# A change to a kernel

A Trainium2 kernel in raw Bass. Each change is traced through the code before it is run; then its result is given, and at the end why.

## The inputs

From the reference program:

~~~python
D_MODEL = 1024
BATCH = 1
SEQ = 256
DEPTH = 2
CTX_LEN = 256
GRID_W = 64
N_MOD = 9
EPS = 1e-6
D_FF = 256 * (-(-(8 * D_MODEL // 3) // 256))
SSD_HEAD_DIM = 64
SSD_HEADS = D_MODEL // SSD_HEAD_DIM
SSD_INNER = SSD_HEADS * SSD_HEAD_DIM
SSD_GROUPS = 2
SSD_STATE = 128
SSD_CONV = 5
SSD_CHUNK = 128
CONV_DIM = SSD_INNER + 2 * SSD_GROUPS * SSD_STATE
POOL_WINDOWS = (2, 4, 8, 16)
N_POOL = len(POOL_WINDOWS)
POOL_WIDTH = D_MODEL
POOL_GROUP = POOL_WIDTH // N_POOL
MIX_A_WIDTH = SSD_INNER + POOL_WIDTH
IN_A = SSD_INNER + CONV_DIM + 2 * SSD_HEADS + POOL_WIDTH
NA_HEAD_DIM = 64
NA_HEADS = D_MODEL // NA_HEAD_DIM
NA_WIDTH = NA_HEADS * NA_HEAD_DIM
WIN_ROWS = 8
WIN_COLS = 16
COL_BLOCK = 16
COL_BAND = COL_BLOCK + WIN_COLS
N_EVEN = (DEPTH + 1) // 2
N_ODD = DEPTH // 2
kernel_name = 'hybrid_ssd_pool_natten_macaron_dit'
_drawn_inputs = setup_inputs
def setup_inputs(seed: int = 0) -> dict:
    key = jax.random.key(seed)
    ks = jax.random.split(key, 26)
    f32 = jnp.float32
    D = D_MODEL
    def nrm(k, shape, scale):
        return jax.random.normal(k, shape, f32) * scale
    dt0 = jnp.exp(jax.random.uniform(ks[14], (N_EVEN, 2, SSD_HEADS), f32, math.log(1e-3), math.log(1e-1)))
    return {
        'x': nrm(ks[0], (BATCH, SEQ, D), 1.0),
        'c': nrm(ks[1], (BATCH, D), 1.0),
        'ctx': nrm(ks[2], (BATCH, CTX_LEN, D), 1.0),
        'c_ctx': nrm(ks[3], (D,), 1.0),
        'ada_w': nrm(ks[4], (DEPTH, D, N_MOD * D), D ** -0.5),
        'ada_b': nrm(ks[5], (DEPTH, N_MOD * D), 0.02),
        'norm_g': 1.0 + nrm(ks[6], (DEPTH, 3, D), 0.1),
        'ffn_w1': nrm(ks[7], (DEPTH, 2, D, D_FF), D ** -0.5),
        'ffn_w3': nrm(ks[8], (DEPTH, 2, D, D_FF), D ** -0.5),
        'ffn_w2': nrm(ks[9], (DEPTH, 2, D_FF, D), D_FF ** -0.5),
        'ssd_in_w': nrm(ks[10], (N_EVEN, D, IN_A), D ** -0.5),
        'ssd_conv_w': nrm(ks[11], (N_EVEN, SSD_CONV, CONV_DIM), SSD_CONV ** -0.5),
        'ssd_conv_b': nrm(ks[12], (N_EVEN, CONV_DIM), 0.02),
        'ssd_dt_bias': dt0 + jnp.log(-jnp.expm1(-dt0)),
        'ssd_a_log': jnp.log(jax.random.uniform(ks[13], (N_EVEN, 2, SSD_HEADS), f32, 1.0, 16.0)),
        'ssd_d': 1.0 + nrm(ks[15], (N_EVEN, SSD_HEADS), 0.1),
        'ssd_norm_g': 1.0 + nrm(ks[16], (N_EVEN, SSD_INNER), 0.1),
        'pool_w': nrm(ks[17], (N_EVEN, N_POOL, POOL_GROUP, POOL_GROUP), POOL_GROUP ** -0.5),
        'pool_scale': 1.0 + nrm(ks[18], (N_EVEN, POOL_WIDTH), 0.1),
        'mix_a_out_w': nrm(ks[19], (N_EVEN, MIX_A_WIDTH, D), MIX_A_WIDTH ** -0.5),
        'na_qkv_w': nrm(ks[20], (N_ODD, D, 3 * NA_WIDTH), D ** -0.5),
        'na_rpb': nrm(ks[21], (N_ODD, NA_HEADS, 2 * WIN_ROWS - 1, 2 * WIN_COLS - 1), 0.2),
        'na_out_w': nrm(ks[22], (N_ODD, NA_WIDTH, D), NA_WIDTH ** -0.5),
        'final_norm_g': 1.0 + nrm(ks[23], (D,), 0.1),
    }
def setup_inputs(seed=0):
    import zlib
    import numpy as np
    out = dict(_drawn_inputs(seed))
    spreads = {}
    factors = {'ssd_conv_b': 7.458, 'ssd_d': 8.0, 'na_rpb': 5.56}
    for name, (base, spread) in spreads.items():
        noise = np.random.default_rng([zlib.crc32(name.encode()), seed]).standard_normal(out[name].shape)
        drawn = base * np.exp(spread * noise) if base else spread * noise
        out[name] = __import__('jax').numpy.asarray(drawn.astype(out[name].dtype))
    for name, factor in factors.items():
        out[name] = (out[name] * factor).astype(out[name].dtype)
    return out
~~~

## The kernel

This version passes the check below. Parts that the changes do not touch are left out, as marked.

~~~python
from contextlib import ExitStack
import concourse.bass as bass
import concourse.mybir as mybir
from concourse.alu_op_type import AluOpType as ALU
import numpy as np
F32, F32R = mybir.dt.float32, mybir.dt.float32r
ACT = mybir.ActivationFunctionType
AX_X = mybir.AxisListType.X
ds = bass.ds
P = 128
D = 1024
KT = D // P
LAT, CTX = 256, 256
TOK = LAT + CTX
# ... lines 15 to 19 left out
PAN = 4
LAG = 3
PANEL = 8 * P
HEADS = 16
HD = 64
# ... lines 25 to 44 left out
class Stage:
    def __init__(self, name, kind, iters, tokens=TOK, norm=None, arg=None, ada=0, ada_iters=0):
        self.name, self.kind, self.iters, self.tokens, self.norm, self.arg = name, kind, iters, tokens, norm, arg
        self.ada, self.ada_iters = ada, ada_iters
        if kind == "up":
            self.panels = [(0, 0, 8, 0, 0, 0, 0), (1, 0, 8, 0, 0, 1, 0), (0, 0, 8, P, 1, 0, 0), (1, 0, 8, P, 1, 1, 0)]
            self.outs = 2
        elif kind == "down":
            self.panels = [(s, k, n, 0, o, 0, 11 * s + k) for o in range(2) for s in range(2)
                           for k, n in ((0, 6), (6, 5))]
            self.outs = 2
        elif kind == "mix":
            self.panels = [(s, 0, 8, P * o, o, 0, 8 * s) for s in (1, 0) for o in range(2)]
            self.outs = 2
        else:
            self.panels = [(o // 2, 0, 8, P * (o % 2), o, 0, 0) for o in range(4)]
            self.outs = 4
# ... lines 62 to 69 left out
STAGES = [
    Stage("ffn0_up", "up", 11, norm=0, arg=(0, 0), ada=4, ada_iters=11), Stage("ffn0_down", "down", 4, arg=(0, 0)),
    Stage("xbc", "lin", 3, norm=1, arg=1024), Stage("pool_in", "lin", 2, arg=2592), Stage("z", "lin", 2, arg=0),
    Stage("mix_out", "mix", 4),
    Stage("ffn1_up", "up", 11, norm=2, arg=(0, 1), ada=16, ada_iters=11), Stage("ffn1_down", "down", 4, arg=(0, 1)),
    Stage("ffn2_up", "up", 11, norm=3, arg=(1, 0), ada=27, ada_iters=9), Stage("ffn2_down", "down", 4, arg=(1, 0)),
    Stage("k", "lin", 2, norm=4, arg=1024), Stage("v", "lin", 2, arg=2048), Stage("q", "lin", 2, tokens=LAT, arg=0),
    Stage("na_out", "lin", 2, tokens=LAT, arg=0),
    Stage("ffn3_up", "up", 11, tokens=LAT, norm=5, arg=(1, 1)), Stage("ffn3_down", "down", 4, tokens=LAT, arg=(1, 1)),
]
RUN = STAGES
_p = _o = _g = _u = 0
for _i, _s in enumerate(STAGES):
    _s.index, _s.panel0, _s.out0, _s.group0, _s.up0 = _i, _p, _o, _g, _u
    _s.bank0 = 4 * (_i % 2)
    _p += len(_s.panels) * _s.iters
    _o += _s.outs * _s.iters
    _g += _s.groups * _s.iters
    _u += _s.outs * _s.iters if _s.kind == "up" else 0
BY = {s.name: s for s in STAGES}
UPDATES = [s for s in STAGES if s.kind in ("down", "mix") or s.name == "na_out"]
for _i, _s in enumerate(UPDATES):
# ... lines 92 to 95 left out
def build(nc, x, ctx_in, vec_in, const_in, inv_in, ada_w, w1, w3, w2, in_w, pool_w, mix_w, qkv_w, rpb, na_w, out):
    ctx = ExitStack()
    with ctx:
        base = [16512]
        def at(name, shape, dt=F32, offset=None):
# ... lines 101 to 103 left out
            if offset is None:
# ... lines 105 to 131 left out
        ones = at("ones", [P, P])
        tmp = [at(f"tmp{i}", [P, TOK]) for i in range(2)]
        ssq = at("ssq", [P, TOK])
# ... lines 135 to 177 left out
        vt_all = at("vt_all", [P, KT, TOK], offset=g_at + 4096 * f)
# ... lines 179 to 181 left out
        v_tok = at("v_tok", [P, 4, D], offset=g_at + 10240 * f)
# ... lines 183 to 192 left out
        ps = [ctx.enter_context(nc.psum_tensor(f"bank{i}", [P, 512], F32)) for i in range(8)]
        ada_bank, stat_bank = ps[6], ps[7]
# ... lines 195 to 202 left out
        out_taken = sem("out_taken")
        silu_done, g_hi_done, g_ready = sem("silu_done"), sem("g_hi_done"), sem("g_ready")
        square_done, ssq_added = sem("square_done"), sem("ssq_added")
        stat_done, var_done, root_done = sem("stat_done"), sem("var_done"), sem("root_done")
# ... lines 207 to 231 left out
        vt_mm, vt_done = sem("vt_mm"), sem("vt_done")
# ... lines 233 to 242 left out
        def output(S, i, o):
            return i * S.outs + (S.out0 + o)
# ... lines 245 to 247 left out
        def walk(eng, step):
            def iteration(S, i, first):
                for j in range(len(S.panels)):
                    q = j - LAG
                    if q >= 0:
                        R, ri = S, i
                    elif not first:
                        R, ri, q = S, i - 1, len(S.panels) + q
                    else:
                        R = RUN[S.index - 1] if S.index else None
                        ri, q = (R.iters - 1, len(R.panels) + q) if R else (0, 0)
                    o = R.closes(q) if R else None
                    step(S, i, j, (R, ri, o) if o is not None else None, first)
            for S in RUN:
                iteration(S, 0, True)
                cuts = [1, S.iters] if not 0 < S.ada_iters < S.iters else [1, S.ada_iters, S.ada_iters + 1, S.iters]
# ... lines 264 to 270 left out
            last = RUN[-1]
            for q in range(LAG):
                o = last.closes(len(last.panels) - LAG + q)
                step(None, 0, q, (last, last.iters - 1, o) if o is not None else None, True)
# ... lines 275 to 280 left out
        def silu_first(S, j, first):
            return S is not None and S.kind == "up" and S.tokens == LAT and j == 0 and not first
# ... lines 283 to 286 left out
        def _(sp):
# ... lines 288 to 309 left out
            def group_loads(S, i, group, before, bi):
                for s in range(2):
                    if before is not None:
# ... lines 313 to 317 left out
            def stage_loads(S, i, first):
                for group in range(S.groups):
                    if first and group == 0:
                        B = RUN[S.index - 1] if S.index else None
# ... lines 322 to 324 left out
            for S in RUN:
# ... lines 326 to 336 left out
                if S.iters <= 2:
                    for i in range(1, S.iters):
                        stage_loads(S, i, False)
                else:
                    with sp.Fori(1, S.iters) as i:
# ... lines 342 to 347 left out
        def _(pool):
# ... lines 349 to 367 left out
            pool.sem_inc(mu_ready, 2)
# ... lines 369 to 386 left out
            pool.wait_ge(panel_used, BY["mix_out"].panel0 + PAN)
# ... lines 388 to 401 left out
            if len(RUN) > BY["ffn1_up"].index:
                pool.wait_ge(out_taken, BY["ffn1_up"].out0 + PAN)
                with pool.Fori(16, 18) as b:
                    ada_quarters(0, b, b * 4)
                with pool.Fori(0, 9 if len(RUN) <= BY["ffn2_up"].index else 18) as b:
                    ada_quarters(1, b, b * 4 + 18 * 4)
            if len(RUN) > BY["na_out"].index:
                pool.wait_ge(panel_used, BY["k"].panel0 + PAN)
# ... lines 410 to 420 left out
                pool.wait_ge(out_taken, BY["na_out"].out0 + PAN)
                pool.wait_ge(panel_used, BY["na_out"].panel0 + PAN)
                pool.wait_ge(vt_done, 8)
                def stage_qk(t, b):
                    if not (isinstance(t, int) and t < 2):
# ... lines 426 to 430 left out
                def staging(t, b, more):
# ... lines 432 to 434 left out
                    nc.gpsimd.tensor_copy(v_s[:], v_tok[:, :, ds(t * P, P)]).then_inc(v_staged, 1)
# ... lines 436 to 438 left out
        def _(pe):
            pe.sem_inc(panel_used, PAN)
            pe.sem_inc(qk_mm, 1)
            pe.sem_inc(pv_mm, 2)
            pe.sem_inc(pt_mm, 4)
            pe.sem_inc(ada_summed, ADA_FIRST)
            def run_panel(S, i, j, first):
                slot, _, nk, _, o, part, k0 = S.panels[j]
                gp = panel(S, i, j)
                N = S.tokens
                acts = (g_hi, g_lo) if S.kind == "down" else (h_hi, h_lo)
                if S.opens(j) and part == 0:
                    pe.wait_ge(out_taken, output(S, i, o) - S.outs + (1 + PAN))
                pe.wait_ge(lo_done, gp + (1 + PAN))
                dst = bank(S, j)[:, 0:N]
                ends = S.closes(j) is not None or S.kind == "up"
                for k in range(nk):
# ... lines 456 to 460 left out
                    a_hi, a_lo = acts[0][:, gk % KT if S.kind == "mix" else gk, 0:N], \
                        acts[1][:, gk % KT if S.kind == "mix" else gk, 0:N]
                    if first and o == 0 and part == 0 or (first and S.kind == "mix"):
                        if S.kind == "down":
                            pe.wait_ge(g_ready, RUN[S.index - 1].up0 + gk + 2)
# ... lines 466 to 472 left out
                    mm = pe.matmul(dst, w_lo, a_hi, start=False, stop=stop)
                mm.then_inc(panel_used, 1)
            def run_after_norm(S):
                N = S.tokens
                for low in (False, True):
                    for j in range(LAG):
                        if not low:
                            if S.opens(j) and S.panels[j][5] == 0:
                                pe.wait_ge(out_taken, output(S, 0, S.panels[j][4]) - S.outs + (1 + PAN))
                            pe.wait_ge(lo_done, panel(S, 0, j) + (1 + PAN))
                        dst = bank(S, j)[:, 0:N]
                        for k in range(KT):
                            w_hi, w_lo = pan_hi[j % PAN][:, k, :], pan_lo[j % PAN][:, k, :]
                            if low:
                                pe.wait_ge(h_ready, KT * S.norm + k + 1)
                                mm = pe.matmul(dst, w_hi, h_lo[:, k, 0:N], start=False, stop=k == KT - 1)
                            else:
                                pe.wait_ge(h_hi_done, KT * S.norm + k + 1)
                                pe.matmul(dst, w_hi, h_hi[:, k, 0:N], start=k == 0, stop=False)
                                pe.matmul(dst, w_lo, h_hi[:, k, 0:N], start=False, stop=False)
                        if low:
                            mm.then_inc(panel_used, 1)
            def ada_sum(b):
                pe.wait_ge(ada_step, b * 16 + (16 + 8))
                pe.wait_ge(mods_done, b + 1)
                for ct in range(4):
                    for v in range(2):
                        mm = pe.matmul(ada_bank[:, 2 * ct + v:2 * ct + v + 1], ada_acc[:, v, ct * P:(ct + 1) * P],
# ... lines 501 to 508 stand in the diff
                    dst = ps[7][:, c * 32:c * 32 + 32]
                    for k in range(KT):
                        a_hi, a_lo = h_hi[:, k, c * P:(c + 1) * P], h_lo[:, k, c * P:(c + 1) * P]
                        pe.matmul(dst, a_hi, dt_hi[:, k, :], start=k == 0, stop=False)
                        pe.matmul(dst, a_hi, dt_lo[:, k, :], start=False, stop=False)
                        mm = pe.matmul(dst, a_lo, dt_hi[:, k, :], start=False, stop=k == KT - 1)
                mm.then_inc(dt_mm, 1)
            def pool_products(g0, banks):
                if g0:
                    pe.wait_ge(pool_hi, 4)
                    pe.wait_ge(pool_lo, 4)
                for g in (g0, g0 + 1):
                    pe.wait_ge(mu_ready, 2 * g + 4)
                    for t in range(2):
                        for k in range(2):
                            mm = pe.matmul(ps[banks + 2 * (g - g0) + t][:], pool_wt[:, g, k, t * P:(t + 1) * P],
                                           mu[g // 2][:, 2 * (g % 2) + k, :], start=k == 0, stop=k == 1)
                        mm.then_inc(pool_mm, 1)
            def turn(dst, src):
                return pe.transpose(dst, src, ident[:])
            def ssd():
                pe.wait_ge(dt_vec, 1)
                pe.wait_ge(tri_loaded, 16)
                pe.wait_ge(out_taken, BY["mix_out"].out0 + PAN)
                pe.wait_ge(pool_lo, 8)
                for which in range(3):
                    for c in range(CHUNKS):
                        for d in range(2):
                            lhs = (tri[:, d, :], tri[:, 2 + d, :], ones[:])[which]
                            at0 = which * P + c * 32 + d * HEADS
                            mm = pe.matmul(ps[4][:, at0:at0 + HEADS], lhs, dta[:, c, d * HEADS:(d + 1) * HEADS],
                                           start=True, stop=True)
                mm.then_inc(sums_mm, 1)
                u = yt = 0
                for g in range(2):
                    for c in range(CHUNKS):
# ... lines 545 to 547 left out
                        for t in range(4):
                            mm = turn(ps[5 + c % 2][:, t * P:(t + 1) * P], xbc[:, 4 * g + t, c * P:(c + 1) * P])
                        mm.then_inc(xt_mm, 1)
# ... lines 551 to 554 left out
                    for c in range(CHUNKS):
                        mm = turn(ps[4][:, c * P:(c + 1) * P], xbc[:, 8 + g, c * P:(c + 1) * P])
                    mm.then_inc(bt_mm, 1)
                    for c in range(CHUNKS):
                        mm = pe.matmul(ps[7][:, c * P:(c + 1) * P], xbc[:, 8 + g, c * P:(c + 1) * P],
                                       xbc[:, 10 + g, c * P:(c + 1) * P], start=True, stop=True)
                    mm.then_inc(cb_mm, 1)
# ... lines 562 to 574 left out
                    for u in range(16 * g, 16 * g + 16):
# ... lines 576 to 579 left out
                        if n == 0:
# ... lines 581 to 583 left out
                                pe.wait_ge(y_sum, CHUNKS * g + c)
                            for d in range(2):
                                pos = ORDER[d].index(c)
                                if pos:
                                    mm = pe.matmul(ps[6 + d][:], xbc[:, 10 + g, c * P:(c + 1) * P],
                                                   states[d][:, pos - 1, :], start=True, stop=True)
                            mm.then_inc(off_mm, 1)
                    turn_y(CHUNKS * g + 3)
            def segments(u):
                pe.wait_ge(seg_ready, u + 1)
                if u > 1:
                    pe.wait_ge(decay_done, u - 1)
                pe.matmul(ps[u % 2][:], tri[:, 2 + UNITS[u][3], :], seg_rhs[u % 2][:].rearrange("p a b -> p (a b)"),
                          start=True, stop=True).then_inc(seg_mm, 1)
            def turn_y(n):
                pe.wait_ge(y_sum, n + 1)
                if n:
                    pe.wait_ge(yt_done, n)
                for t in range(4):
                    mm = turn(ps[4][:, t * P:(t + 1) * P], tmp[0][:, t * P:(t + 1) * P])
                mm.then_inc(yt_mm, 1)
            def diagonal(u, n, c):
                quad, d = n // 2, n % 2
                pe.wait_ge(weight_done, u + 1)
                for hh in range(4):
                    hx = 4 * quad + hh
                    mm = pe.matmul(ps[2 + c % 2][:, hx * HD:(hx + 1) * HD], weight[u % 2][:, hh, :],
# ... lines 611 to 624 stand in the diff
                    a, qt = n // 2, n % 2
                    pe.wait_ge(q_staged, t * 2 + 2)
                    pe.wait_ge(s_ctx, t * 4 + (n + 1))
                    pe.wait_ge(s_done, t * 4 + (n + 1))
                    pe.matmul(ps[n][:], q_s[b][a * HD:(a + 1) * HD, qt * P:(qt + 1) * P],
                              k_s[b][a * HD:(a + 1) * HD, :], start=True, stop=True).then_inc(qk_mm, 1)
                def pair(t, b, more):
                    for a in range(2):
                        pe.wait_ge(pt_act, t * 2 + (a + 1))
                        pe.wait_ge(pt_dve, t * 2 + (a + 1))
                        for qt in range(2):
                            pe.wait_ge(p_norm, t * 4 + (2 * a + qt + 1))
                            for kt in range(4):
                                dst = ps[4 + kt // 2][:, (kt % 2) * LAT + qt * P:(kt % 2) * LAT + (qt + 1) * P]
                                mm = turn(dst, score[b][:, 2 * a + qt, kt * P:(kt + 1) * P])
                        mm.then_inc(pt_mm, 1)
                        if more:
                            scores(t + 1, 1 - b, 2 * a)
                            scores(t + 1, 1 - b, 2 * a + 1)
                        pe.wait_ge(pt_act, t * 2 + (a + 2))
                        pe.wait_ge(pt_dve, t * 2 + (a + 2))
                        if a == 0:
                            pe.wait_ge(v_staged, t + 1)
                            pe.wait_ge(o_done, t + 1)
                        for kt in range(4):
                            mm = pe.matmul(ps[6][a * HD:(a + 1) * HD, 0:LAT], v_s[:, kt, a * HD:(a + 1) * HD],
                                           prob_t[a][:, kt, :], start=kt == 0, stop=kt == 3)
                        mm.then_inc(pv_mm, 1)
# ... lines 653 to 655 left out
            def ada_product(b, k):
# ... lines 657 to 659 left out
                mm = pe.matmul(ps[2 + b][0:2, :], cond[:, :, k], ada_first[:, b, k, :], start=k == 0, stop=k == KT - 1)
                if k == KT - 1:
                    mm.then_inc(rows_mm, 1)
            pe.wait_ge(x_loaded, 32)
            pe.wait_ge(const_loaded, 16)
            for t in range(KT):
                if t > 1:
                    pe.wait_ge(x_taken, t - 1)
                for c in range(4):
                    mm = turn(ps[t % 2][:, c * P:(c + 1) * P], x_in[:, c, t * P:(t + 1) * P])
                mm.then_inc(x_turned, 1)
# ... lines 671 to 674 left out
            for b in range(1, ADA_FIRST):
                for k in range(KT):
                    ada_product(b, k)
                if b == 1:
                    stat(0, TOK)
            for b in range(ADA_FIRST):
                pe.wait_ge(rows_taken, b + 1)
                for t in range(4):
                    c = 4 * b + t
                    mm = pe.transpose(ada_bank[:, 2 * c:2 * c + 2], ada_rows[:, b, t * P:(t + 1) * P], ident[0:2, 0:2])
            mm.then_inc(rows_turned, 1)
            for S in RUN:
                if S.norm:
                    stat(S.norm, LAT if S.norm == 5 else TOK)
                if S.name == "pool_in":
                    dt_products()
                if S.name == "mix_out":
                    pool_products(2, 4)
                    ssd()
                    pe.wait_ge(yt_done, 2 * CHUNKS)
                if S.name == "na_out":
                    attention()
                    pe.wait_ge(o_done, 9)
                if S.norm is not None:
                    run_after_norm(S)
                for j in range(0 if S.norm is None else LAG, len(S.panels)):
                    if S.name == "pool_in" and j == 3:
                        pe.wait_ge(dt_taken, 1)
                    run_panel(S, 0, j, True)
                    if S.kind == "mix" and j == 0:
                        pe.wait_ge(gn_added, 8)
                        pe.matmul(stat_bank[:], ones[:], ssq[:], start=True, stop=True).then_inc(gn_stat, 1)
                    if S.ada_iters and j == 3:
                        ada_sum(S.ada)
                if S.name == "ffn0_down":
                    ada_sum(15)
# ... lines 711 to 716 stand in the diff
                        for j in range(len(S.panels)):
                            run_panel(S, 1, j, False)
                        continue
                    with pe.Fori(a, b) as i:
                        for j in range(len(S.panels)):
# ... lines 722 to 729 stand in the diff
                for t in range(4):
                    mm = turn(ps[n][:, t * P:(t + 1) * P], y_out[:, 4 * half + t, c * P:(c + 1) * P])
                mm.then_inc(f_turned, 1)
        @block.scalar
        def _(act):
            act.sem_inc(conv_done, 2)
            act.sem_inc(s_ctx, 4)
            act.sem_inc(pt_act, 1)
            link = [0]
            def square(q, og, t, N):
                act.wait_ge(out_taken, og) if og is not None else act.wait_ge(x_taken, q + 1)
                act.wait_ge(ssq_added, q + 1)
                nc.scalar.activation(tmp[0][:, 0:N], trunk[:, ds(t, 1), 0:N].rearrange("p a b -> p (a b)"),
                                     ACT.Square).then_inc(square_done, 1)
            def root(n, N):
                act.wait_ge(var_done, n + 1)
                nc.scalar.activation(tmp[1][:, 0:N], tmp[0][:, 0:N], ACT.Sqrt).then_inc(root_done, 1)
            def norm(n, N, shift):
                if n:
                    root(n, N)
                for t in range(KT):
                    act.wait_ge(normed, KT * n + t + 1)
                    for v in range(N // LAT):
                        ins = nc.scalar.activation(h_hi[:, t, v * LAT:(v + 1) * LAT],
                                                   h_mid[:, t, v * LAT:(v + 1) * LAT], ACT.Identity,
                                                   bias=mods[:, shift + t, v:v + 1])
                    ins.then_inc(h_hi_done, 1)
            def tend(S, i, o):
                og = output(S, i, o)
                last = max(j for j in range(len(S.panels)) if S.panels[j][4] == o)
                N = S.tokens
                if S.kind == "up":
                    ug = i * 2 + (S.up0 + o)
                    act.wait_ge(panel_used, panel(S, i, last) + (1 + PAN))
                    act.wait_ge(out_taken, og + PAN)
                    nc.scalar.activation(tmp[0][:, 0:N], ps[S.bank0 + 2 * o][:, 0:N], ACT.Silu
                                         ).then_inc(silu_done, 1)
                    act.wait_ge(out_taken, og + (1 + PAN))
                    nc.scalar.activation(g_hi[:, ds(i * 2 + o, 1), 0:N].rearrange("p a b -> p (a b)"),
                                         tmp[1][:, 0:N], ACT.Copy).then_inc(g_hi_done, 1)
                elif S in UPDATES:
                    t = i * S.outs + o
                    square(t + KT * S.update, og + (1 + PAN), t, N)
                elif S.name == "xbc":
                    c = i * 4 + o
                    pad, acc = conv_pad[o % 2], tmp[o % 2]
                    act.wait_ge(panel_used, panel(S, i, last) + (1 + PAN))
                    act.wait_ge(conv_step, c * TAPS + TAPS)
                    nc.scalar.activation(pad[:, :, 2:2 + LAT], ps[S.bank0 + o][:].rearrange("p (s t) -> p s t", s=2),
                                         ACT.Copy).then_inc(out_taken, 1)
                    act.wait_ge(out_taken, og + (1 + PAN))
# ... lines 781 to 784 left out
                    if not (isinstance(i, int) and c == 0):
                        conv_silu(c - 1, (o - 1) % 2)
                elif S.name == "pool_in":
# ... lines 788 to 790 left out
                    nc.scalar.activation(pool_u[c % 2][:, :, PAD:PAD + LAT],
                                         ps[S.bank0 + o][:].rearrange("p (s t) -> p s t", s=2), ACT.Copy
                                         ).then_inc(out_taken, 1)
                    act.wait_ge(out_taken, og + (1 + PAN))
                    act.sem_inc(pool_in_taken, 1)
# ... lines 796 to 802 left out
            def conv_silu(c, slot):
                act.wait_ge(conv_step, c * TAPS + 3 * TAPS)
                nc.scalar.activation(xbc[:, ds(c, 1), :].rearrange("p a b -> p (a b)"), tmp[slot][:], ACT.Silu
# ... lines 806 to 811 left out
            def step(S, i, j, prior, first):
                if silu_first(S, j, first):
                    tend(*prior)
                    prior = None
                if S is not None:
# ... lines 817 to 824 left out
                if prior is not None:
                    tend(*prior)
                if first and j == LAG - 1:
                    after(RUN[S.index - 1].name if S is not None and S.index else "start" if S is not None else "end",
                          S)
                if S is not None and S.name == "z" and not first and j == PAN - 1:
                    for n in range(4):
                        pooled(n)
            def after(name, S):
# ... lines 834 to 839 left out
                if name == "z":
                    act.wait_ge(out_taken, BY["mix_out"].out0 + PAN)
# ... lines 842 to 857 left out
                    nc.scalar.activation(tmp[1][:], tmp[0][:], ACT.Sqrt).then_inc(gn_root, 1)
# ... lines 859 to 885 left out
                if S is not None and S.norm is not None:
                    norm(S.norm, S.tokens, (S.norm // 3) * 72 + 24 * (S.norm % 3))
                if name == "ffn0_down":
                    act.wait_ge(mixer_loaded, 48)
                    nc.scalar.activation(dt_hi[:], dt_raw[:], ACT.Copy).then_inc(dt_hi_done, 1)
                if name == "end":
                    root(len([s for s in UPDATES if s in RUN]), LAT)
                    for n in range(2):
                        act.wait_ge(f_turned, 2 * n + 2)
                        nc.scalar.activation(y_tok[:, n, 512:1024], ps[2 * n + 1][:], ACT.Copy
                                             ).then_inc(f_taken_act, 1)
            act.wait_ge(vec_loaded, 16)
            nc.scalar.activation(cond[:].rearrange("p a b -> p (a b)"), vec[:, 0:16], ACT.Silu).then_inc(cond_done, 1)
            for t in range(KT):
                square(t, None, t, TOK)
            root(0, TOK)
            walk(act, step)
        @block.vector
        def _(dve):
            link = [0]
            def chain(ins):
                link[0] += 1
                ins.then_inc(dve_link, 1)
                dve.wait_ge(dve_link, link[0])
            def tt(o, a, b, op):
                return nc.vector.tensor_tensor(o, a, b, op)
            nc.vector.memset(ones[:], 1.0).then_inc(ones_done, 1)
            dve.wait_ge(ones_done, 1)
            chain(nc.vector.memset(ssq[:], 0.0))
            dve.sem_inc(lo_done, PAN)
            dve.sem_inc(out_taken, PAN)
            dve.sem_inc(ssq_added, 1)
            dve.sem_inc(ada_step, 8 + 16 * ADA_FIRST)
            dve.sem_inc(g_ready, 1)
            dve.sem_inc(mods_done, 1)
            dve.sem_inc(s_done, 4)
# ... lines 922 to 927 stand in the diff
            def ada_quarter(b, q):
                dve.wait_ge(ada_loaded[q % 2], (b - ADA_FIRST) * 32 + ((q // 2) * 16 + 16))
                for kk in range(2):
                    for v in range(2):
                        n = 4 * q + 2 * kk + v
                        k = 2 * q + kk
                        dve.wait_ge(ada_step, b * 16 + (n - 2 + 1 + 8))
                        if n < 2:
                            ins = nc.vector.tensor_scalar(ada_acc[:, v, :], ada_raw[q % 2][:, kk, :],
                                                          cond[:, v, k:k + 1], None, ALU.mult)
                        else:
                            ins = nc.vector.scalar_tensor_tensor(out=ada_acc[:, v, :], in0=ada_raw[q % 2][:, kk, :],
                                                                 scalar=cond[:, v, k:k + 1], in1=ada_acc[:, v, :],
                                                                 op0=ALU.mult, op1=ALU.add)
                        ins.then_inc(ada_step, 1)
            def ada_take(b):
                dve.wait_ge(ada_summed, b + 1)
                tt(mods[:, ds(b * 4, 4), :], ada_bank[:, 0:8].rearrange("p (t v) -> p t v", v=2),
                   vec[:, ds(b * 4 + VEC["ada_b"], 4)][:, :, None].to_broadcast([P, 4, 2]), ALU.add
                   ).then_inc(mods_done, 1)
            def set_gate(l, chunk, factor):
                c0 = l * 72 + chunk * 8
                dve.wait_ge(mods_done, (c0 + 8) // 4 + 1)
                chain(nc.vector.tensor_scalar(gate[:], mods[:, c0:c0 + 8, :], factor, None, ALU.mult))
            def rstd(n, N, stat_sem, count, var_sem, root_sem):
                dve.wait_ge(stat_sem, count)
                nc.vector.tensor_scalar(tmp[0][:, 0:N], stat_bank[:, 0:N], 1.0 / D, EPS, ALU.mult, ALU.add
                                        ).then_inc(var_sem, 1)
                dve.wait_ge(root_sem, count)
                chain(nc.vector.reciprocal(ssq[:, 0:N], tmp[1][:, 0:N]))
            def norm(n, N):
# ... lines 959 to 961 left out
                V = N // LAT
# ... lines 963 to 967 left out
                if n:
                    rstd(n, N, stat_done, n + 1, var_done, root_done)
                for t in range(KT):
                    for v in range(V):
                        sl = slice(v * LAT, (v + 1) * LAT)
                        ins = nc.vector.scalar_tensor_tensor(out=h_mid[:, t, sl], in0=trunk[:, t, sl],
                                                             scalar=norm_scale[:, t, v:v + 1], in1=ssq[:, sl],
# ... lines 975 to 985 left out
                chain(nc.vector.memset(ssq[:], 0.0))
            def update(S, i, o):
                og, t = output(S, i, o), i * S.outs + o
# ... lines 989 to 995 left out
                ins.then_inc(out_taken, 1)
                add_square(t + KT * S.update, S.tokens)
            def conv(S, i, o):
                c = i * 4 + o
                pad = conv_pad[o % 2]
                acc3 = tmp[o % 2][:].rearrange("p (s t) -> p s t", s=2)
# ... lines 1002 to 1037 left out
            def ssd():
# ... lines 1039 to 1045 left out
                def offs(g, c):
# ... lines 1047 to 1050 left out
                    for d in on:
                        chain(tt(heads(tmp[on.index(d)][:]), heads(ps[6 + d][:]), by_head(exps[:, 0], c, d, g),
                                 ALU.mult))
                    if len(on) > 1:
                        chain(tt(tmp[0][:], tmp[0][:], tmp[1][:], ALU.add))
                def finish(n):
                    dve.wait_ge(diag_mm, 4 * n + 4)
                    tt(tmp[0][:], tmp[0][:], ps[2 + n % 2][:], ALU.add).then_inc(y_sum, 1)
# ... lines 1059 to 1068 left out
                def add_squares(n):
                    g, c = n // CHUNKS, n % CHUNKS
                    dve.wait_ge(gn_square, n + 1)
                    part = ssq[:, c * P:(c + 1) * P]
# ... lines 1073 to 1079 left out
                for g in range(2):
# ... lines 1081 to 1101 left out
                    for n in range(6):
# ... lines 1103 to 1109 left out
                        else:
                            dve.wait_ge(state_done, 6 * g + n)
                            chain(tt(heads(tmp[1][:]), heads(states[d][:, pos - 1, :]), by_head(exps[:, 2], c, d, g),
                                     ALU.mult))
                            tt(states[d][:, pos, :], tmp[1][:], ps[5 + n % 2][:], ALU.add).then_inc(state_done, 1)
                    for u in range(16 * g, 16 * g + 16):
                        c, n, done = u % 16 // 4, u % 4, u // 4
                        dve.wait_ge(decay_done, u + 1)
                        if u > 1:
                            dve.wait_ge(diag_mm, u - 1)
                        tt(weight[u % 2][:], decay[u % 2][:], over_heads(cb[n % 2][:, c, :]), ALU.mult
                           ).then_inc(weight_done, 1)
                        if n == 0 and c:
                            finish(done - 1)
                        if n == 0 and done > 1:
                            add_squares(done - 2)
                        if n == 1 and c:
                            skip(done - 1)
                        if n == 2:
                            offs(g, c)
                    finish(CHUNKS * g + 3)
                    skip(CHUNKS * g + 3)
                add_squares(CHUNKS * 2 - 2)
                add_squares(CHUNKS * 2 - 1)
                rstd(0, TOK, gn_stat, 1, gn_var, gn_root)
                def scaled(t):
                    g0 = VEC["gn_g"] + t
                    nc.vector.scalar_tensor_tensor(out=xbc[:, t, :], in0=xbc[:, t, :], scalar=vec[:, g0:g0 + 1],
                                                   in1=ssq[:], op0=ALU.mult, op1=ALU.mult).then_inc(y_gated, 1)
                scaled(0)
                for t in range(KT):
                    if t + 1 < KT:
                        scaled(t + 1)
                    dve.wait_ge(y_hi_done, t + 1)
# ... lines 1144 to 1153 stand in the diff
                    for n in rows:
                        dve.wait_ge(s_ctx, t * 4 + (n + 5))
                        nc.vector.scalar_tensor_tensor(
                            out=score[b][:, n, 0:LAT].rearrange("p (r c) -> p r c", r=ROWS),
                            in0=ps[n][:, 0:LAT].rearrange("p (r c) -> p r c", r=ROWS), scalar=HD ** -0.5,
                            in1=bias[:, n % 2, ds(t * 2 + a, 1), :, :].rearrange("p h r c -> p (h r) c"),
                            op0=ALU.mult, op1=ALU.add).then_inc(s_done, 1)
                    for n in rows:
                        dve.wait_ge(s_done, t * 4 + (n + 5))
                        nc.vector.reduce_max(smax[:, n, 0:1], score[b][:, n, :], AX_X).then_inc(max_found, 1)
                        dve.wait_ge(max_found, t * 4 + (n + 1))
                        nc.vector.tensor_scalar(smax[:, n, 1:2], smax[:, n, 0:1], -1.0, None, ALU.mult
                                                ).then_inc(max_done, 1)
                    for n in rows:
                        dve.wait_ge(p_done, t * 4 + (n + 1))
                        nc.vector.reciprocal(smax[:, n, 3:4], smax[:, n, 2:3]).then_inc(sum_inverted, 1)
                        dve.wait_ge(sum_inverted, t * 4 + (n + 1))
                        nc.vector.tensor_scalar(score[b][:, n, :], score[b][:, n, :], smax[:, n, 3:4], None, ALU.mult
                                                ).then_inc(p_norm, 1)
                def pair(t, b, more):
                    for a in range(2):
                        dve.wait_ge(pt_mm, t * 2 + (a + 5))
                        nc.vector.tensor_copy(prob_t[a][:, 2:4, :].rearrange("p a b -> p (a b)"), ps[5][:]
                                              ).then_inc(pt_dve, 1)
                        if more:
                            soften(t + 1, 1 - b, a)
                    dve.wait_ge(pv_mm, t * 2 + 4)
# ... lines 1181 to 1187 left out
            def tend(S, i, o):
                og = output(S, i, o)
                last = max(j for j in range(len(S.panels)) if S.panels[j][4] == o)
                if S.kind == "up":
                    ug = i * 2 + (S.up0 + o)
                    N = S.tokens
# ... lines 1194 to 1196 left out
                    tt(tmp[1][:, 0:N], tmp[0][:, 0:N], ps[S.bank0 + 2 * o + 1][:, 0:N], ALU.mult
                       ).then_inc(out_taken, 1)
                    dve.wait_ge(g_hi_done, ug + 1)
                    g_t = ds(i * 2 + o, 1)
                    tt(g_lo[:, g_t, 0:N].rearrange("p a b -> p (a b)"), tmp[1][:, 0:N],
                       g_hi[:, g_t, 0:N].bitcast(F32).rearrange("p a b -> p (a b)"), ALU.subtract
# ... lines 1203 to 1205 left out
                if S in UPDATES:
# ... lines 1207 to 1211 left out
                else:
                    if S.name == "z" and i == 0 and o == 0:
                        dve.wait_ge(mu_ready, KT + 2)
                    dst = {"z": zs, "k": kt_all, "v": vt_all, "q": qt_all}[S.name]
                    N = S.tokens
                    nc.vector.tensor_copy(dst[:, 4 * i + o, 0:N], ps[S.bank0 + o][:, 0:N]).then_inc(out_taken, 1)
            def step(S, i, j, prior, first):
                if silu_first(S, j, first):
                    tend(*prior)
                    prior = None
                if S is not None:
                    slot, k0, nk, c0, _, _, _ = S.panels[j]
                    down = S.kind == "down"
                    dve.wait_ge(hi_done, panel(S, i, j) + 1)
                    src = raw[slot][:, 0:(11 * P if down else 16 * P)].rearrange("p (k m) -> p k m", k=11 if down else 8)
                    tt(pan_lo[j % PAN][:, 0:nk, :], src[:, k0:k0 + nk, c0:c0 + P],
                       pan_hi[j % PAN][:, 0:nk, :].bitcast(F32), ALU.subtract).then_inc(lo_done, 1)
                ada = S is not None and S.ada_iters and (i < S.ada_iters if isinstance(i, int) else
                                                         S.at < S.ada_iters)
                pend = S is not None and S.ada_iters and not first and (i <= S.ada_iters if isinstance(i, int)
                                                                        else S.at <= S.ada_iters)
                if pend and j == 1:
                    ada_take(i + (S.ada - 1))
                if ada and not first and j >= 1:
                    ada_quarter(i + S.ada, j - 1)
                B = RUN[S.index - 1] if S is not None and S.index and first and j == 0 else None
                if pend and j == 0:
                    ada_quarter(i + (S.ada - 1), 3)
                elif B and B.ada_iters == B.iters:
                    ada_quarter(B.ada + B.iters - 1, 3)
                if prior is not None:
                    tend(*prior)
# ... lines 1244 to 1252 stand in the diff
            def after(name, S):
                if name.endswith("_up"):
                    A = BY[name]
# ... lines 1256 to 1264 stand in the diff
                if name == "xbc":
                    dt_steps()
                if name == "z":
                    for n in range(4, 8):
                        pooled(n)
                    ssd()
                    set_gate(0, 5, 1.0)
                if name in ("k", "v"):
                    half = int(name == "v")
                    dve.wait_ge(bias_loaded, 128 * (half + 1))
                    dve.wait_ge(mask_loaded, 16)
                    tt(bias[:, half, :, :, :].rearrange("p h r c -> p (h r) c"),
                       bias_rev[:, :, :, ::-1].rearrange("p h r c -> p (h r) c"),
                       na_mask[:, None, :].to_broadcast([P, HEADS * ROWS, GRID_W]), ALU.add).then_inc(masked, 1)
                if name == "q":
                    attention()
                    set_gate(1, 5, 1.0)
                if S is not None and S.norm is not None:
                    norm(S.norm, S.tokens)
                if name == "ffn0_down":
                    for pad in conv_pad:
                        chain(nc.vector.memset(pad[:], 0.0))
                    dve.sem_inc(conv_step, 2 * TAPS)
                    dve.wait_ge(dt_hi_done, 1)
                    tt(dt_lo[:], dt_raw[:], dt_hi[:].bitcast(F32), ALU.subtract).then_inc(dt_split, 1)
                if name == "end":
                    n = len([s for s in UPDATES if s in RUN])
                    rstd(n, LAT, stat_done, n + 1, var_done, root_done)
                    for t in range(KT):
                        g0 = VEC["final_g"] + t
                        nc.vector.scalar_tensor_tensor(out=y_out[:, t, :], in0=trunk[:, t, 0:LAT],
                                                       scalar=vec[:, g0:g0 + 1], in1=ssq[:, 0:LAT],
# ... lines 1297 to 1304 left out
            rstd(0, TOK, stat_done, 1, var_done, root_done)
# ... lines 1306 to 1348 left out
~~~

## The check

Each version is built for the chip and then run in the instruction-level simulator with its race detector on. The run must end, and the outputs must be finite and agree with the reference within bounds. A version can fail by a data race, a semaphore race, a deadlock, NaN or inf, wrong values, a read of memory that it has not written, or a refusal by the build. The simulator fills memory that was never written with NaN and refuses most reads of bytes that still belong to an earlier tile.

## Change 1, to the kernel above

~~~diff
--- before.py
+++ after.py
@@ -501,8 +501,10 @@
                                        ones[:, 0:1], start=True, stop=True)
                 mm.then_inc(ada_summed, 1)
             def stat(n, N):
-                pe.wait_ge(ssq_added, KT * (n + 1) + 1)
-                pe.matmul(stat_bank[:, 0:N], ones[:], ssq[:, 0:N], start=True, stop=True).then_inc(stat_done, 1)
+                pe.wait_ge(ssq_added, KT * (n + 1))
+                pe.matmul(stat_bank[:, 0:N], ones[:], ssq[:, 0:N], start=True, stop=False)
+                pe.wait_ge(square_done, KT * (n + 1))
+                pe.matmul(stat_bank[:, 0:N], ones[:], tmp[0][:, 0:N], start=False, stop=True).then_inc(stat_done, 1)
             def dt_products():
                 pe.wait_ge(dt_split, 1)
                 for c in range(CHUNKS):
@@ -611,14 +613,15 @@
                                    xd[d][:, c, hx * HD:(hx + 1) * HD], start=n == 0 and hh == 0,
                                    stop=n == 3 and hh == 3, skip_group_check=True)
                 mm.then_inc(diag_mm, 1)
+            def turn_v():
+                pe.wait_ge(out_taken, BY["q"].out0 + PAN)
+                for t in range(KT):
+                    if t > 3:
+                        pe.wait_ge(vt_done, t - 3)
+                    for c in range(4):
+                        mm = turn(ps[4 + t % 4][:, c * P:(c + 1) * P], vt_all[:, t, c * P:(c + 1) * P])
+                    mm.then_inc(vt_mm, 1)
             def attention():
-                for t in range(KT):
-                    pe.wait_ge(out_taken, BY["v"].out0 + BY["v"].outs * BY["v"].iters + PAN)
-                    if t > 1:
-                        pe.wait_ge(vt_done, t - 1)
-                    for c in range(4):
-                        mm = turn(ps[4 + t % 2][:, c * P:(c + 1) * P], vt_all[:, t, c * P:(c + 1) * P])
-                    mm.then_inc(vt_mm, 1)
                 pe.wait_ge(out_taken, BY["na_out"].out0 + PAN)
                 pe.wait_ge(vt_done, 8)
                 def scores(t, b, n):
@@ -711,6 +714,8 @@
                 cuts = [1, S.iters] if not 0 < S.ada_iters < S.iters else [1, S.ada_iters, S.iters]
                 for a, b in zip(cuts, cuts[1:]):
                     if S.iters <= 2:
+                        if S.name == "q":
+                            turn_v()
                         if S.name == "z":
                             pe.wait_ge(out_taken, BY["z"].out0 + PAN)
                             pool_products(0, 4)
@@ -722,8 +727,7 @@
                             run_panel(S, i, j, False)
                             if a < S.ada_iters and j == 2:
                                 ada_sum(i + S.ada)
-            pe.wait_ge(ssq_added, KT * (len([s for s in UPDATES if s in RUN]) + 1) + 1)
-            pe.matmul(stat_bank[:, 0:LAT], ones[:], ssq[:, 0:LAT], start=True, stop=True).then_inc(stat_done, 1)
+            stat(len([s for s in UPDATES if s in RUN]), LAT)
             for n in range(4):
                 c, half = n // 2, n % 2
                 pe.wait_ge(f_normed, KT)
@@ -922,6 +926,9 @@
             dve.sem_inc(pt_dve, 1)
             dve.sem_inc(o_done, 1)
             def add_square(q, N):
+                if isinstance(q, int) and q % KT == KT - 1:
+                    dve.sem_inc(ssq_added, 1)
+                    return
                 dve.wait_ge(square_done, q + 1)
                 dve.wait_ge(ssq_added, q + 1)
                 tt(ssq[:, 0:N], ssq[:, 0:N], tmp[0][:, 0:N], ALU.add).then_inc(ssq_added, 1)
@@ -1144,10 +1151,6 @@
                     tt(y_lo[:, t, :], xbc[:, t, :], y_hi[:, t, :].bitcast(F32), ALU.subtract).then_inc(y_ready, 1)
                 chain(nc.vector.memset(ssq[:], 0.0))
             def attention():
-                for t in range(KT):
-                    dve.wait_ge(vt_mm, t + 1)
-                    nc.vector.tensor_copy(v_tok[:, :, t * P:(t + 1) * P],
-                                          ps[4 + t % 2][:].rearrange("p (c e) -> p c e", c=4)).then_inc(vt_done, 1)
                 dve.wait_ge(masked, 2)
                 def soften(t, b, a):
                     rows = (2 * a, 2 * a + 1)
@@ -1244,9 +1247,16 @@
                 if S is not None and S.name == "z" and not first and j == PAN - 1:
                     for n in range(4):
                         pooled(n)
+                if S is not None and S.name == "q" and not first and j == PAN - 1:
+                    for t in range(KT):
+                        dve.wait_ge(vt_mm, t + 1)
+                        nc.vector.tensor_copy(v_tok[:, :, t * P:(t + 1) * P],
+                                              ps[4 + t % 4][:].rearrange("p (c e) -> p c e", c=4)).then_inc(vt_done, 1)
                 if first and j == LAG - 1:
                     after(RUN[S.index - 1].name if S is not None and S.index else "start" if S is not None else "end",
                           S)
+                if S is not None and S.name == "ffn0_down" and first and LAG <= j < LAG + 4:
+                    ada_quarter(15, j - LAG)
                 if ada and first and j == 3:
                     for q in range(3):
                         ada_quarter(i + S.ada, q)
@@ -1256,9 +1266,6 @@
                     if A.ada_iters == A.iters:
                         ada_take(A.ada + A.iters - 1)
                     l, half = A.arg
-                    if name == "ffn0_up":
-                        for q in range(4):
-                            ada_quarter(15, q)
                     set_gate(l, 2 if half == 0 else 8, 0.5)
                 if name == "ffn0_down":
                     ada_take(15)
~~~

### Trace

1. Hunks in order.
 - PE `stat`: waits `ssq_added` one lower, accumulates `ssq` then `tmp[0]` into `stat_bank` (ps[7]), and waits `square_done` between.
 - PE `turn_v`: the V transposes move out of `attention`, use ps[4..7] instead of ps[4..5], and wait `vt_done` t-3.
 - PE stage loop: `turn_v()` is called for "q" before the panels of iteration 1.
 - PE tail: the final statistic goes through `stat`.
 - DVE `add_square`: the eighth add becomes a bare `sem_inc`.
 - DVE `attention`: the `v_tok` copies leave.
 - DVE `step`: those copies come back at "q", not first, j == 3; the quarters of ada block 15 run at j = 3..6 of ffn0_down.
 - DVE `after`: those quarters leave ffn0_up's end.

2. `stat` counts. `ssq_added` starts at 1. For n = 0, adds q = 0..6 bring it to 8 = KT*(0+1), and the bare increment brings it to 9. Square 8 needs q+1 = 9, so the count carries on. For n = 1, adds 8..14 give 16, as waited. `square_done` reaches 8 after square 7. So the totals agree. The sum is ssq (7 squares) plus `tmp[0]` (the eighth), each summed over partitions by `ones`. All operands are F32 in SBUF and the output is one bank.

3. Does the `isinstance(q, int) and q % KT == KT - 1` test catch exactly t = 7? ffn0_down has 8 panels and closes at 3 and 7, so with LAG 3 the output t = 2i+1 is tended at j = 2 of the next iteration. For i = 3 that is the next stage's first pass, where ri = R.iters-1 is an int: t = 7. Inside the loop t is an expression, at most 6. mix_out's o = 1 and na_out's o = 3 are also tended in the next stage. The test is exact.

4. Is the bare `sem_inc` ordered behind add 6? The removed `dve.wait_ge(ssq_added, q + 1)` waited for add 6 to finish. Now `dve.sem_inc(ssq_added, 1)` has no such wait. The Trainium skill's PSUM page says an increment carried by a sequencer instruction is not a completion signal. If it fired early, the question is whether square 7 could overwrite `tmp[0]` under add 6. Between them DVE issues at least the t = 7 trunk update and its waits, partly in left-out lines, so this is left open here as possible and not certain.

5. Is ps[7] free when `stat`'s first matmul runs? For the down and mix stages the outputs number two, and the bank function is left out. For na_out (index 13, bank0 = 4, four outputs) o = 3 sits in ps[7], going by the `ps[S.bank0 + o]` of the lin stages. Its update is q = 47. `stat(5)` starts once `ssq_added` is 48, which is add 46, the o = 2 output at j = 1 of ffn3_up. The o = 3 update, which reads ps[7], is at j = 2. Nothing makes the `start=True` matmul wait for that read. The old wait of 49 implied square 47, which waited for the update. This is a conflict on bank 7 at stage 14, if the run gets there.

6. `turn_v` buffers. "q" has index 12, so bank0 = 0 and its outputs use ps[0..3]. "v" used ps[4..7]. `pe.wait_ge(out_taken, BY["q"].out0 + PAN)` requires all v outputs to be copied to `vt_all`, so banks 4..7 are free and the source is written. The first four transposes go to ps[4], ps[5], ps[6], ps[7] with no further wait. At t = 4 the wait is `pe.wait_ge(vt_done, 1)`.

7. Who gives `vt_done` 1? DVE, in step("q", 1, 3), after `if prior is not None: tend(*prior)`. What is `prior` there? j = 3, q = j - LAG = 0, so R = S, ri = 1. A lin stage's panel 0 runs over all 8 k and is the only panel of o = 0, so it closes: the prior is ("q", 1, 0). `tend` then takes the branch with `nc.vector.tensor_copy(dst[:, 4 * i + o, 0:N], ps[S.bank0 + o][:, 0:N])`. The copy reads the product of panel 0 of iteration 1.

8. When does PE make that product? The loop runs `turn_v()` first, then `run_panel(S, 1, j, False)`. So panel ("q", 1, 0) follows all eight transposes in PE's order. PE stands at t = 4 on `vt_done` >= 1. DVE stands in `tend("q", 1, 0)` until PE has finished that panel. The wait itself is in left-out lines before it (1203 to 1205), but the copy cannot be right without a wait on `panel_used`, as the printed ACT branch of `tend` does with `panel(S, i, last) + (1 + PAN)`. Neither side can move: a cycle.

9. Could another path break it? `vt_done` is incremented only by those copies; the old ones in DVE's `attention` are removed. The earlier DVE steps of the iteration, j = 0..2, tend outputs 1..3 of iteration 0, which PE has finished, so DVE does arrive at j = 3. `first` is False for i = 1. The similar "z" case does not form a cycle: `pool_products(0, 4)` fills four banks and never waits for `pooled`. Eight tiles in four banks make the difference here.

10. Ada block 15. `ada_quarter(15, 0..3)` at j = 3..6 comes after `after("ffn0_up")` at j = 2, where `ada_take(14)` waits `ada_summed` 15, so `ada_acc` is free to overwrite. PE's `ada_sum(15)` comes after all first-pass panels and waits `ada_step` 15*16 + 24 and `mods_done` 16; DVE reaches both through panels that PE has already run. `tend` at j = 6 needs panel 3, which PE runs before `ada_sum(15)`. No cycle. `ada_take(15)` follows in `after("ffn0_down")`.

11. Weighing. The cycle in stage "q" is met on every schedule once that stage is reached. The bank 7 conflict lies two stages later and would not be reached. The early increment of `ssq_added` in the prologue could be reported before either, but is only possible. The forecast is a hang: PE waiting for `vt_done` 1, DVE waiting for q's panel 0 of iteration 1.

Verdict before the run: it deadlocks (chance of passing: 4 in 100).

### Result

The version failed with a semaphore race.

~~~text
SemaphoreRace: PE (I-1086) waits for semaphore $119 ssq_added >= 8, which can be met by DVE (I-8589) (incremented it to 7), DVE (I-8594) (incremented it to 8) and also by DVE (I-8589) (incremented it to 7), DVE (I-8597) (incremented it to 9): on hardware the wait may pass after either.
~~~

## Trying a fix

Step 4: bare `dve.sem_inc(ssq_added, 1)` (I-8597, to 9) can overtake add 6 (I-8594, to 8), so after I-8589 (7) it meets PE's wait for 8. Restore its wait. The patch also mends steps 7-8's q cycle and step 5's unprotected bank 7.

~~~diff
--- before.py
+++ after.py
@@ -503,6 +503,6 @@
             def stat(n, N):
                 pe.wait_ge(ssq_added, KT * (n + 1))
+                pe.wait_ge(square_done, KT * (n + 1))
                 pe.matmul(stat_bank[:, 0:N], ones[:], ssq[:, 0:N], start=True, stop=False)
-                pe.wait_ge(square_done, KT * (n + 1))
                 pe.matmul(stat_bank[:, 0:N], ones[:], tmp[0][:, 0:N], start=False, stop=True).then_inc(stat_done, 1)
             def dt_products():
@@ -928,4 +928,5 @@
             def add_square(q, N):
                 if isinstance(q, int) and q % KT == KT - 1:
+                    dve.wait_ge(ssq_added, q + 1)
                     dve.sem_inc(ssq_added, 1)
                     return
@@ -1243,4 +1244,9 @@
                 elif B and B.ada_iters == B.iters:
                     ada_quarter(B.ada + B.iters - 1, 3)
+                if S is not None and S.name == "q" and not first and j == PAN - 1:
+                    for t in range(KT):
+                        dve.wait_ge(vt_mm, t + 1)
+                        nc.vector.tensor_copy(v_tok[:, :, t * P:(t + 1) * P],
+                                              ps[4 + t % 4][:].rearrange("p (c e) -> p c e", c=4)).then_inc(vt_done, 1)
                 if prior is not None:
                     tend(*prior)
@@ -1248,9 +1254,4 @@
                     for n in range(4):
                         pooled(n)
-                if S is not None and S.name == "q" and not first and j == PAN - 1:
-                    for t in range(KT):
-                        dve.wait_ge(vt_mm, t + 1)
-                        nc.vector.tensor_copy(v_tok[:, :, t * P:(t + 1) * P],
-                                              ps[4 + t % 4][:].rearrange("p (c e) -> p c e", c=4)).then_inc(vt_done, 1)
                 if first and j == LAG - 1:
                     after(RUN[S.index - 1].name if S is not None and S.index else "start" if S is not None else "end",
~~~

The bare increment now follows all counted adds. DVE drains `vt_mm` before it waits for q's next product, so PE gets `vt_done` 1. Square 47 waits for the bank 7 update, and `stat` now waits for that square before writing. Counts and space are unchanged. The remaining risk is the earlier `v_tok` write and the later block 15 quarters, both beside left-out lines. Chance of passing: 77 in 100.

The patched version passed the check.

The run confirms the restored `dve.wait_ge(ssq_added, q + 1)`: it orders the bare increment and cures the race. No run tested the hunks for "q" and bank 7 alone, so neither fault is proven; the cycle also rests on a wait in `tend` that stands in left-out lines. The patched version was not run on a chip. The swap in `stat` adds more order than needed: every statistic's first matmul now waits for the eighth square. An `out_taken` wait for n = 5 alone would keep that overlap, provided that no output of a down or mix stage lies in ps[7]; the bank function that decides this is left out.

## Why change 1 failed

The rule is the message's: a wait may not be met by different sets of increments. A later increment that the wait did not count, and that could stand in for one it did count, is harmless only when it is ordered after the wait or after the increments that were counted. In the first kernel every add waited for the one before, and `stat` waited for 9, the full count.

A chip could be harmed. The Trainium skill's PSUM page says the sequencer waits for earlier instructions to be dispatched, not completed. PE could read `ssq` before add 6 lands (not run).

The trace in hindsight. Step 4 found the unordered `dve.sem_inc(ssq_added, 1)` but followed it only to `tmp[0]` and closed it as "possible and not certain". It did not ask which waits the early increment could meet. Step 2 had counted just the one order of increments. The check lists "a semaphore race" as a failure, so an alternative set of increments suffices; no bad timing is needed. Step 4 also leaned on the t = 7 trunk update as lying between; `update` is a stage's work, and the DVE lines of the prologue, where n = 0 falls, are left out.

Step 11 therefore ranked the "q" cycle first, though the prologue comes long before it. Neither that cycle nor the bank 7 conflict of step 5 was met in a run.

To carry over. When a completing instruction's increment is replaced by a bare `sem_inc` and its waits go too, check whether an earlier threshold on that semaphore can be met with the bare increment standing in for an unfinished one.
